# A change to a kernel

A Trainium2 kernel in raw Bass. Each change is traced through the code before it is run; then its result is given, and at the end why.

## The inputs

From the reference program:

~~~python
D_MODEL = 1024
BATCH = 1
SEQ = 512
DEPTH = 1
D_RNN = D_MODEL
RNN_HEADS = 8
RNN_BLOCK = D_RNN // RNN_HEADS
RNN_CONV = 4
RG_C = 8.0
ATT_HEADS = 8
HEAD_DIM = 128
ATT_WIDTH = ATT_HEADS * HEAD_DIM
Q_BLOCK = 128
D_FF = 3 * D_MODEL
FFN_CONV = 3
EPS = 1e-6
IN_SPLITS = (D_RNN, D_RNN, ATT_WIDTH, ATT_WIDTH, ATT_WIDTH, D_MODEL, D_MODEL)
D_IN = sum(IN_SPLITS)
CHUNK = 64
LEFT_CHUNKS = 8
BAND = LEFT_CHUNKS + 1
EPS_2 = 1e-5
D_FF_2 = 2816
SSD_HEADS = 16
SSD_HEAD_DIM = 64
SSD_INNER = SSD_HEADS * SSD_HEAD_DIM
SSD_GROUPS = 2
SSD_STATE = 128
CONV_WIDTH = 4
CONV_DIM = SSD_INNER + 2 * SSD_GROUPS * SSD_STATE
ATT_HEAD_DIM = 64
ATT_INNER = ATT_HEADS * ATT_HEAD_DIM
MAX_REL = 256
MIX_WIDTH = SSD_INNER + ATT_INNER
PROJ_DIM = SSD_INNER + CONV_DIM + SSD_HEADS + 3 * ATT_INNER
_drawn_inputs = setup_inputs
def setup_inputs(seed=0):
    out = dict(first_inputs(seed))
    for name, value in second_inputs(seed + 1).items():
        if name != "x":
            out[name + "_2"] = value
    return out
def setup_inputs(seed=0):
    import zlib
    import numpy as np
    out = dict(_drawn_inputs(seed))
    spreads = {}
    factors = {'conv_b': 4.909,
     'rg_ba': 37.598,
     'rg_bx': 8.0,
     'q_norm_g': 8.0,
     'k_norm_g': 8.0,
     'ffn_conv_b': 8.0,
     'ffn1_norm_2': 7.065,
     'mix_norm_2': 11.895,
     'conv_b_2': 29.282,
     'ssd_norm_2': 121.722,
     'rel_bias_2': 36.23,
     'ffn2_norm_2': 30.112,
     'final_norm_2': 22.394,
     'd_skip_2': 64.0}
    for name, (base, spread) in spreads.items():
        noise = np.random.default_rng([zlib.crc32(name.encode()), seed]).standard_normal(out[name].shape)
        drawn = base * np.exp(spread * noise) if base else spread * noise
        out[name] = __import__('jax').numpy.asarray(drawn.astype(out[name].dtype))
    for name, factor in factors.items():
        out[name] = (out[name] * factor).astype(out[name].dtype)
    return out
~~~

## The kernel

This version passes the check below. Parts that the changes do not touch are left out, as marked.

~~~python
import numpy as np
import concourse.bass as bass
from concourse import mybir
from contextlib import ExitStack
F32 = mybir.dt.float32
F32R = mybir.dt.float32r
BF16 = mybir.dt.bfloat16
ACT = mybir.ActivationFunctionType
ALU = mybir.AluOpType
AX = mybir.AxisListType
P = 128
S = 512
D = 1024
KD = D // P
HEADS = 8
NJ1 = 3 * D // P
NJ2 = 2816 // P
NT = S // P
RING = 4
BLOCKS = 8
UNIT = BLOCKS * P
ARENA_COLS = 26 * S + 264
EPS1 = 1e-6
EPS2 = 1e-5
NEG = -1e30
SEG_OFF = [0, 512, 1024, 896]
SEG_BANK = [(0, 0), (1, 0), (2, 0), (1, 384)]
SEG_W = [S - P * i for i in range(NT)]
BANK_PART = [(0, 512, 0), (1, 512, 512), (2, 256, 1024)]
TRI = 1280
U_ADA = 0
U_HEAD = U_ADA + RING
HEAD_UNITS = 12
U_OUT1 = U_HEAD + HEADS * HEAD_UNITS
U_UP1 = U_OUT1 + 8
U_DN1 = U_UP1 + 2 * NJ1
U_UPA = U_DN1 + 24
U_DNA = U_UPA + 2 * NJ2
U_BC = U_DNA + 24
U_PAIR = U_BC + 5
PAIR_UNITS = 8
U_OUT2 = U_PAIR + 4 * PAIR_UNITS
U_UPB = U_OUT2 + 12
U_DNB = U_UPB + 2 * NJ2
N_UNITS = U_DNB + 24
ADA_FIRST = 16
ADA_BY_PE = (1, 4, 6, 9, 12, 14)
ADA_BY_DVE = tuple(_c for _c in range(ADA_FIRST) if _c not in ADA_BY_PE)
N_FIRST = len(ADA_BY_DVE)
SPLIT_BEFORE = {U_HEAD: 0}
for _from, _to, _n in ((U_HEAD, U_OUT1, 7 * HEADS), (U_OUT1, U_UP1, 8), (U_UP1, U_DN1, 2 * NJ1),
                       (U_DN1, U_UPA, 24), (U_UPA, U_DNA, 2 * NJ2), (U_DNA, U_BC, 24), (U_BC, U_PAIR, 5),
                       (U_PAIR, U_OUT2, 28), (U_OUT2, U_UPB, 12), (U_UPB, U_DNB, 2 * NJ2)):
    SPLIT_BEFORE[_to] = SPLIT_BEFORE[_from] + _n
Q, K, ADA0, V, ADA1, XR, ADA2, YR, ADA3, GA, GATES, GB = range(HEAD_UNITS)
HEAD_SPLIT = {Q: (0, 0), K: (1, 1), V: (2, 0), XR: (3, 1), YR: (4, 0), GA: (5, 1), GB: (6, 0),
              HEAD_UNITS + Q: (7, 0), HEAD_UNITS + K: (8, 1)}
HEAD_ADA = (ADA0, ADA1, ADA2, ADA3)
BIAS = 7
def split_at(base, loc):
    if base == U_HEAD:
        n, slot = HEAD_SPLIT[loc]
        return SPLIT_BEFORE[base] + n, slot
    if base == U_PAIR and loc > BIAS:
        return SPLIT_BEFORE[base] + loc - 1, (base + loc) % 2
    return SPLIT_BEFORE[base] + loc, (base + loc) % 2
def per_iteration(base, stride):
    return 7 if base in (U_HEAD, U_PAIR) else stride
POOL_TILES = 3
POOL_LOW = {8: 0, 24: 3, 32: 6, 40: 9, 48: 12}
LOW = {0: 0, 8: 8, 16: 13, 24: 21, 32: 26, 40: 31, 48: 36}
VEC_SIZES = [("c", 8), ("ada_b", 48), ("norm1_g", 8), ("conv_w", 32), ("conv_b", 8), ("rg_ba", 8),
# ... lines 73 to 76 left out
VEC = {}
# ... lines 78 to 81 left out
N_VEC = _at
def program(nc, xt_in, vec_in, ada_in, stream, out):
    ctx = ExitStack()
    with ctx:
        def sb(name, shape, dt=F32):
            return ctx.enter_context(nc.sbuf_tensor(name, shape, dt))
        def sem(name):
            return ctx.enter_context(nc.semaphore(name))
        XT = sb("XT", [P, KD * S])
        HH = sb("HH", [P, KD * S], F32R)
        HL = sb("HL", [P, KD * S], F32R)
        with ExitStack() as hidden:
            FH = hidden.enter_context(nc.sbuf_tensor("FH", [P, NJ1 * S], F32R))
            FL = hidden.enter_context(nc.sbuf_tensor("FL", [P, NJ1 * S], F32R))
        with ExitStack() as mixers:
            ARENA = mixers.enter_context(nc.sbuf_tensor("ARENA", [P, ARENA_COLS], F32))
            MIX = mixers.enter_context(nc.sbuf_tensor("MIX", [P, KD * S], F32))
            MH = mixers.enter_context(nc.sbuf_tensor("MH", [P, 4 * S], F32R))
            ML = mixers.enter_context(nc.sbuf_tensor("ML", [P, 4 * S], F32R))
            PARTS = mixers.enter_context(nc.sbuf_tensor("PARTS", [P, 2 * TRI], F32R))
        region = ctx.enter_context(nc.sbuf_tensor("region", [P, 2 * NJ1 * S], F32))
        ring = sb("ring", [P, RING, UNIT])
        WH = sb("WH", [P, 2, UNIT], F32R)
        WL = sb("WL", [P, 2, UNIT], F32R)
        vec = sb("vec", [P, N_VEC])
        MOD = sb("MOD", [P, 48])
# ... lines 108 to 115 left out
        ADA = sb("ADA", [P, 4 * P])
# ... lines 117 to 120 left out
        ones = sb("ones", [P, P])
# ... lines 122 to 129 left out
        SS = sb("SS", [P, S])
        SQ = sb("SQ", [P, S])
        RT = sb("RT", [P, S])
        RS = sb("RS", [P, S])
        TG = sb("TG", [P, 2, S])
        CG = sb("CG", [P, 2, S])
        CV = sb("CV", [P, 2, S])
        def arena():
            at = [0]
            def take(n):
                at[0] += n
                assert at[0] <= ARENA_COLS, at[0]
                return ARENA[:, at[0] - n:at[0]]
            return take
        def mixer1_tiles():
            t = arena()
            d = {n: t(S) for n in "QR QSQ KR KSQ RQ RK VT GY SGA SGB XC RG IG AD TH M2 IX HS YA YB".split()}
            d.update(QN=d["QR"], KN=d["KR"], RSQ=d["RQ"], RSK=d["RK"], A2=d["M2"], ML=d["M2"], U=d["IX"])
            d["XR"] = t(S + 4)[:, 0:S + 3]
            d["PH"], d["PL"] = PARTS[:, 0:TRI], PARTS[:, TRI:2 * TRI]
            for n in ("AZ", "AT"):
                d[n] = t(TRI)
            d["EZ"] = d["LP"] = d["PP"] = d["AZ"]
            d["VF"] = d["AZ"][:, 0:S]
            return d
# ... lines 155 to 187 left out
        bank = [ctx.enter_context(nc.psum_tensor(f"bank{b}", [P, S], F32)) for b in range(8)]
        def v(name, k=0, n=1):
            return vec[:, VEC[name] + k:VEC[name] + k + n]
        def vd(name, k):
            return vec[:, bass.ds(k + VEC[name], 1)]
        def tile_of(T, m):
            return T[:, m * S:(m + 1) * S] if isinstance(m, int) else T[:, bass.ds(m * S, S)]
        def first_unit(col):
            return ring[:, col, :] if col < RING else ARENA[:, (col - RING) * UNIT:(col - RING + 1) * UNIT]
        def seg_bank(first, i, lo=0):
            b, c = SEG_BANK[i]
            return bank[first[b]][:, c + lo:c + SEG_W[i]]
# ... lines 200 to 223 left out
        res_done = sem("res_done")
        sq_done = sem("sq_done")
        ss_done = sem("ss_done")
        ss_clear = sem("ss_clear")
        ms_done = sem("ms_done")
        rt_done = sem("rt_done")
        rc_done = sem("rc_done")
        dg_done = sem("dg_done")
        rs_done = sem("rs_done")
        h_mul = sem("h_mul")
        h_add = sem("h_add")
        up_act = sem("up_act")
        ff_done = sem("ff_done")
        N_RES = 6
        names = ("q_evac k_evac v_evac v_tr xr_evac q_ms k_ms rq_done rk_done rsq rsk qn_done kn_done "
                 "gy_done conv_done z_done absz_done ez_done lnp_done p_done ph_done pl_done s_done att_done pv_done "
                 "sga_done sgb_done r_mm i_mm rg_sig ig_sig a_dec th_dec a2_done m2_done mult_done "
                 "ix_done u_done scan_done ya_done yb_done mix_done").split()
        q = {n: sem("m1_" + n) for n in names}
        cgv_act = sem("cgv_act")
        cg_dve = sem("cg_dve")
        cv_dve = sem("cv_dve")
        names = ("bc_conv bc_tap bc_silu dt_z dt_abs dt_exp dt_ln dt_sp dt_la cs_done tr_dt tr_evac "
                 "g_mm g_evac g_mask xs_conv xs_tap xs_silu xs_tr xd_done sel_done csb_done "
                 "dd_done ed_done mm_done y_mm y_skip z_silu yz_done yss_done qk_evac v_evac v_tr pv_mm "
                 "s_mm s_add s_max s_neg s_exp s_rec s_nrm t_mm t_evac o_high o_low "
                 "yms yrt yrc ydg yrs ynorm").split()
        r = {n: sem("m2_" + n) for n in names}
        block = ctx.enter_context(nc.Block())
        @block.sync
        def _(sp):
            sp.dma_start(vec[:, :], vec_in).then_inc(vec_in_s, 16)
            for u in range(RING):
                sp.dma_start(ring[:, u, :], stream[u]).then_inc(arrived[u], 16)
            for i in range((ADA_FIRST - RING) // 2):
                if i == 1:
                    sp.dma_start(XT[:, :], xt_in).then_inc(x_in_s, 16)
                two = slice(2 * i * UNIT, 2 * (i + 1) * UNIT)
                sp.dma_start(ARENA[:, two], ada_in[:, two]).then_inc(ada_arrived[i], 16)
            def next_unit(base, loc, i, stride):
                u = base + loc + RING
                src = stream[u] if isinstance(i, int) else stream[bass.ds(i * stride + u, 1)].rearrange("a p n -> (a p) n")
                sp.dma_start(ring[:, u % RING, :], src).then_inc(arrived[u % RING], 16)
            def after_split(base, loc, i=0, stride=0):
                sp.wait_ge(w_low, i * per_iteration(base, stride) + (split_at(base, loc)[0] + 1))
                next_unit(base, loc, i, stride)
            def all_split(base, units, body=4):
                with sp.Fori(0, units // body) as i:
                    for j in range(body):
                        after_split(base, j, i, body)
            for col in range(RING):
                if col in ADA_BY_DVE:
                    sp.wait_ge(ada_mul, ADA_BY_DVE.index(col) + 1)
                else:
                    sp.wait_ge(unit_done, col + 1)
                next_unit(U_ADA, col, 0, 0)
            with sp.Fori(0, HEADS) as h:
# ... lines 281 to 300 left out
            for k in range(0, KD, 2):
                sp.wait_ge(h_mul, 8 * (N_RES - 1) + k + 2)
                sp.dma_start(out[:, k * S:(k + 2) * S], XT[:, k * S:(k + 2) * S]).then_inc(out_s, 16)
            sp.wait_ge(out_s, 16 * KD // 2)
        @block.gpsimd
        def _(pool):
            n = [0]
            def step(ins):
                n[0] += 1
                ins.then_inc(pool_step, 1)
                pool.wait_ge(pool_step, n[0])
            def keep(t, cmp, fill, pattern, mult, base=0):
                step(nc.gpsimd.affine_select(out=t, in_=t, compare_op=cmp, fill=fill, base=base,
                                             pattern=pattern, channel_multiplier=mult))
# ... lines 315 to 330 left out
            def split(base, loc, n, i=0, stride=0, per=0):
                u = base + loc
                slot = split_at(base, loc)[1]
                pool.wait_ge(w_high, i * per + (n + 1))
                nc.gpsimd.tensor_tensor(WL[:, slot, :], ring[:, u % RING, :], WH[:, slot, :].bitcast(F32),
                                        ALU.subtract).then_inc(w_low, 1)
            def split_units(first, end):
                start = U_OUT1 if first < U_PAIR else U_OUT2
                loops = (end - first) // 4
                if loops > 1:
                    with pool.Fori(0, loops) as i:
                        for j in range(4):
                            split(start, first - start + j, SPLIT_BEFORE[start] + first - start + j, i, 4, 4)
                else:
                    loops = 0
                for u in range(first + 4 * loops, end):
                    split(start, u - start, SPLIT_BEFORE[start] + u - start)
            def lows(before):
                for k in range(POOL_TILES):
                    pool.wait_ge(h_high, before + k + 1)
                    nc.gpsimd.tensor_tensor(tile_of(HL, k), tile_of(MIX, k), tile_of(HH, k).bitcast(F32),
                                            ALU.subtract).then_inc(pool_low, 1)
# ... lines 353 to 365 left out
            GS = mixer2_tiles()["GS"]
# ... lines 367 to 388 left out
        def _(pe):
            mm = nc.tensor.matmul
            def unit_wait(base, loc, i=0, stride=0):
                u = base + loc
                pe.wait_ge(arrived[u % RING], 16 * (u // RING + 1) + i * (16 * (stride // RING)))
            def blk(base, loc, b, n=1):
                return ring[:, (base + loc) % RING, b * P:(b + n) * P]
            def part(W, base, loc, b):
                return W[:, split_at(base, loc)[1], b * P:(b + 1) * P]
            def split_wait(base, loc, i=0, per=0):
                pe.wait_ge(w_low, i * per + (split_at(base, loc)[0] + 1))
            def low_wait(before, k):
                if before in POOL_LOW and k < POOL_TILES:
                    pe.wait_ge(pool_low, POOL_LOW[before] + k + 1)
                else:
                    pe.wait_ge(h_low, LOW[before] + k + 1 - (POOL_TILES if before in POOL_LOW else 0))
            def product(out_ap, base, loc, xh, xl, n, start=True, stop=True, ready=None):
                for k in range(n):
                    if ready is not None:
                        pe.wait_ge(h_high, ready + k + 1)
                    mm(out_ap, part(WL, base, loc, k), xh(k), start=(start and k == 0), stop=False)
                    mm(out_ap, part(WH, base, loc, k), xh(k), start=False, stop=False)
                for k in range(n):
                    if ready is not None:
                        low_wait(ready, k)
                    last = mm(out_ap, part(WH, base, loc, k), xl(k), start=False, stop=(stop and k == n - 1))
                return last
            def project(out_ap, base, loc, i=0, stride=0, ready=None):
                split_wait(base, loc, i, per_iteration(base, stride))
                product(out_ap, base, loc, lambda k: tile_of(HH, k), lambda k: tile_of(HL, k), KD,
                        ready=ready).then_inc(unit_done, 1)
            def token_sums(b):
                for t in range(NT):
                    last = mm(bank[b][:, t:t + 1], SS[:, t * P:(t + 1) * P], ones[:, 0:1], start=True, stop=True)
                return last
            def spread(b):
                return mm(bank[b][:, :], ones[:, :], RT[:, :], start=True, stop=True)
            def sum_squares(n):
                pe.wait_ge(ss_done, 8 * (n + 1))
                token_sums(7).then_inc(ms_done, 1)
                pe.wait_ge(dg_done, n + 1)
                spread(7).then_inc(rs_done, 1)
            def ada(col, n, i=0, per=0):
                pe.wait_ge(ada_sum, i * per + (n + 1))
                mm(bank[6][:, bass.ds(col, 1)], ADA[:, (n % 4) * P:(n % 4 + 1) * P], ones[:, 0:1],
                   start=True, stop=True).then_inc(unit_done, 1)
            pe.wait_ge(consts, 1)
            pe.wait_ge(vec_in_s, 16)
            for col in range(ADA_FIRST):
                if col in ADA_BY_DVE:
                    n = ADA_BY_DVE.index(col)
                    pe.wait_ge(ada_sum, n + 1)
                    last = mm(bank[6][:, col:col + 1], ADA[:, (n % 4) * P:(n % 4 + 1) * P], ones[:, 0:1], start=True, stop=True)
                else:
                    if col < RING:
                        unit_wait(U_ADA, col)
                    else:
                        pe.wait_ge(ada_arrived[(col - RING) // 2], 16)
                    for k in range(KD):
                        last = mm(bank[6][:, col:col + 1], first_unit(col)[:, k * P:(k + 1) * P], v("c", k),
                                  start=(k == 0), stop=(k == KD - 1))
                last.then_inc(unit_done if col < RING else ada_col, 1)
                if col == 10:
                    pe.wait_ge(sum0_done, KD - 1)
                    token_sums(7).then_inc(ms_done, 1)
            pe.wait_ge(dg_done, 1)
            spread(7).then_inc(rs_done, 1)
            M = mixer1_tiles()
            def head_q(h, ready):
                project(bank[0][:, :], U_HEAD, Q, h, HEAD_UNITS, ready=ready)
            def head_rest(h):
                def proj(b, loc):
                    project(bank[b][:, :], U_HEAD, loc, h, HEAD_UNITS)
                pe.wait_ge(q["rg_sig"], h + 1)
                proj(1, K)
# ... lines 464 to 467 left out
                pe.wait_ge(q["q_evac"], 2 * h + 2)
                mm(bank[0][:, :], ones[:, :], M["QSQ"], start=True, stop=True).then_inc(q["q_ms"], 1)
                pe.wait_ge(q["k_evac"], 2 * h + 2)
                mm(bank[1][:, :], ones[:, :], M["KSQ"], start=True, stop=True).then_inc(q["k_ms"], 1)
                pe.wait_ge(q["yb_done"], h + 1)
                proj(7, XR)
# ... lines 474 to 494 left out
                pe.wait_ge(q["rk_done"], h + 1)
                mm(bank[1][:, :], blk(U_HEAD, GATES, 0), M["XC"], start=True, stop=True).then_inc(q["r_mm"], 1)
                pe.wait_ge(q["gy_done"], h + 1)
                mm(bank[5][:, :], blk(U_HEAD, GATES, 1), M["XC"], start=True, stop=True).then_inc(unit_done, 1)
                pe.wait_ge(q["rq_done"], h + 1)
                proj(0, GB)
# ... lines 501 to 511 left out
            def head_out(h):
                pe.wait_ge(q["att_done"], 3 * h + 3)
                pe.wait_ge(q["sga_done"], h + 1)
                for i in range(NT):
                    last = mm(bank[7][:, i * P:S], M["VT"][:, i * P:(i + 1) * P],
                              M["AT"][:, SEG_OFF[i]:SEG_OFF[i] + SEG_W[i]], start=(i == 0), stop=(i == NT - 1))
                last.then_inc(q["pv_done"], 1)
# ... lines 519 to 530 left out
            def ffn(u_up, u_dn, nj, before, n_res, conv, ready):
                with pe.Fori(0, nj // 2) as i:
                    for jl in range(2):
                        if conv:
                            pe.wait_ge(cg_dve, i * 4 + (2 * jl + 2))
                        else:
                            pe.wait_ge(up_act, i * 2 + (before + jl + 1))
                        project(bank[2 * jl][:, :], u_up, 2 * jl, i, 4, ready=None if jl else ready)
                        if conv:
                            pe.wait_ge(cv_dve, i * 4 + (2 * jl + 2))
                        else:
                            pe.wait_ge(ff_done, i * 2 + (before + jl + 1))
                        project(bank[2 * jl + 1][:, :], u_up, 2 * jl + 1, i, 4)
                with pe.Fori(0, 2) as i:
                    for m in range(4):
                        pe.wait_ge(res_done, i * 4 + (8 * n_res + m - 3))
                        for n in range(3):
                            if m == 0:
                                pe.wait_ge(ff_done, 2 + before + min((n + 1) * BLOCKS, nj))
                            split_wait(u_dn, 3 * m + n, i, 12)
                            product(bank[4 + m][:, :], u_dn, 3 * m + n,
                                    lambda k: tile_of(FH, n * BLOCKS + k), lambda k: tile_of(FL, n * BLOCKS + k),
                                    min(BLOCKS, nj - n * BLOCKS), n == 0, n == 2).then_inc(unit_done, 1)
# ... lines 554 to 558 left out
            N = mixer2_tiles()
# ... lines 560 to 563 left out
            def g_product(g):
                for i in (0, 1, 3, 2):
                    last = mm(seg_bank((0, 1, 2), i), N["BT"][:, g * S + i * P:g * S + (i + 1) * P],
                              N["CT"][:, g * S + i * P:(g + 1) * S], start=(i != 3), stop=True, skip_group_check=True)
                last.then_inc(r["g_mm"], 1)
# ... lines 569 to 584 left out
            def pair(t, is_last):
                def proj(b, loc):
                    project(bank[b][:, :], U_PAIR, loc, t, PAIR_UNITS)
                def source_rows(a, b):
                    pe.wait_ge(r["xs_silu"], 2 * t + a + 1)
                    for i in range(NT):
                        last = nc.tensor.transpose(bank[b][:, i * P:(i + 1) * P], N["XS"][a][:, i * P:(i + 1) * P], ident[:, :])
                    last.then_inc(r["xs_tr"], 1)
                def spread_cs(a, hh, b):
                    pe.wait_ge(r["sel_done"], 4 * t + 2 * a + hh + 1)
                    pe.wait_ge(r["cs_done"], 3)
                    mm(bank[b][:, :], N["SELH"][:, hh * P:(hh + 1) * P], N["CSH"], start=True, stop=False)
                    mm(bank[b][:, :], N["SELH"][:, hh * P:(hh + 1) * P], N["CSL"], start=False, stop=True).then_inc(r["csb_done"], 1)
                def head_y(a, hh, b):
                    pe.wait_ge(r["mm_done"], 4 * t + 2 * a + hh + 1)
                    for i in range(NT):
                        last = mm(bank[b][hh * 64:(hh + 1) * 64, i * P:S], N["XD"][a][:, i * P + hh * 64:i * P + (hh + 1) * 64],
                                  N[f"ED{hh}"][:, SEG_OFF[i]:SEG_OFF[i] + SEG_W[i]], start=(i == 0), stop=(i == NT - 1))
                    last.then_inc(r["y_mm"], 1)
# ... lines 604 to 615 left out
                def turn(hh):
                    pe.wait_ge(r["s_nrm"], 8 * t + 4 * hh + 4)
                    for j in range(NT):
                        for i in range(j, NT):
                            b, c = SEG_BANK[j]
                            b = (5, 6, 0)[b]
                            at = SEG_OFF[3 - i] + j * P
                            last = nc.tensor.transpose(bank[b][:, c + (i - j) * P:c + (i - j + 1) * P],
                                                       N["SC"][:, at:at + P], ident[:, :])
                    last.then_inc(r["t_mm"], 1)
                def values(hh):
                    pe.wait_ge(r["t_evac"], 6 * t + 3 * hh + 6)
                    for j in range(NT):
                        last = mm(bank[7][hh * 64:(hh + 1) * 64, j * P:S], N["V2"][:, j * P + hh * 64:j * P + (hh + 1) * 64],
                                  N["PT"][:, SEG_OFF[j]:SEG_OFF[j] + SEG_W[j]], start=(j == 0), stop=(j == NT - 1))
                    last.then_inc(r["pv_mm"], 1)
# ... lines 632 to 663 left out
                if is_last:
                    pe.wait_ge(r["yss_done"], 8)
                    token_sums(4).then_inc(r["yms"], 1)
                    turn(1)
                    pe.wait_ge(r["ydg"], 1)
                    spread(4).then_inc(r["yrs"], 1)
                else:
                    proj(3, 8)
# ... lines 672 to 698 left out
                        last.then_inc(unit_done, 1)
                    elif k == 11:
                        last.then_inc(r["yms"], 1)
            sum_squares(4)
            ffn(U_UPB, U_DNB, NJ2, NJ1 + NJ2, 5, False, 48)
            sum_squares(5)
        @block.scalar
        def _(act):
            A = nc.scalar.activation
            def norm(n, eps):
                A(sqrt_scratch[:, :], one[:, :], ACT.Sqrt)
                act.wait_ge(ms_done, n + 1)
                A(RS[:, 0:NT], bank[7][:, 0:NT], ACT.Sqrt, bias=eps[:, :], scale=1.0 / D).then_inc(rt_done, 1)
            def weight_high(base, loc, i=0, stride=0):
                u = base + loc
                act.wait_ge(arrived[u % RING], i * (16 * (stride // RING)) + 16 * (u // RING + 1))
                A(WH[:, split_at(base, loc)[1], :], ring[:, u % RING, :], ACT.Copy).then_inc(w_high, 1)
            def weights_only(base, units, body=4):
                with act.Fori(0, units // body) as i:
                    for j in range(body):
                        act.wait_ge(unit_done, i * body + (base + j + 1))
                        weight_high(base, j + 2, i, body)
            def high(n, col=None):
                for k in range(KD):
                    act.wait_ge(h_mul, 8 * n + k + 1)
                    if col is None:
                        A(tile_of(HH, k), tile_of(MIX, k), ACT.Copy).then_inc(h_high, 1)
                    else:
                        A(tile_of(HH, k), tile_of(MIX, k), ACT.Identity, bias=MOD[:, col + k:col + k + 1]).then_inc(h_high, 1)
            def high_of_mix(done, before):
                for k in range(KD):
                    act.wait_ge(done, before + k + 1)
                    A(tile_of(HH, k), tile_of(MIX, k), ACT.Copy).then_inc(h_high, 1)
            for s_, by in ((up_act, 2), (q["rg_sig"], 1), (q["ig_sig"], 1), (r["t_evac"], 3)):
                act.sem_inc(s_, by)
# ... lines 734 to 737 left out
            act.wait_ge(prep_a, 1)
            A(lam_t[:, 8:16], lam_t[:, 0:8], ACT.Exp, scale=-1.0).then_inc(prep_a, 1)
            act.wait_ge(prep_a, 2)
            A(lam_t[:, 16:24], lam_t[:, 8:16], ACT.Ln, bias=one[:, :]).then_inc(prep_a, 1)
            A(aneg[:, :], v("a_log_2"), ACT.Exp).then_inc(prep_a, 1)
            act.wait_ge(consts, 1)
# ... lines 744 to 746 left out
            for k in range(KD):
                A(tile_of(MIX, k), tile_of(XT, k), ACT.Square).then_inc(sq0_done, 1)
            norm(0, eps1)
            weight_high(U_HEAD, 0)
# ... lines 751 to 753 left out
            M = mixer1_tiles()
            with act.Fori(0, HEADS) as h:
                def finished(loc):
                    act.wait_ge(unit_done, h * HEAD_UNITS + (U_HEAD + loc + 1))
# ... lines 758 to 768 left out
                act.wait_ge(q["q_ms"], h + 1)
                A(M["RQ"], bank[0][:, :], ACT.Sqrt, bias=eps1[:, :], scale=1.0 / P).then_inc(q["rq_done"], 1)
                act.wait_ge(q["k_ms"], h + 1)
                A(M["RK"], bank[1][:, :], ACT.Sqrt, bias=eps1[:, :], scale=1.0 / P).then_inc(q["rk_done"], 1)
                finished(XR)
                A(M["XR"][:, 3:3 + S], bank[7][:, :], ACT.Copy).then_inc(q["xr_evac"], 1)
# ... lines 775 to 783 left out
                act.wait_ge(q["absz_done"], 3 * h + 3)
                A(M["EZ"], M["AZ"], ACT.Exp, scale=-1.0).then_inc(q["ez_done"], 1)
                act.wait_ge(q["ez_done"], h + 1)
                A(M["LP"], M["EZ"], ACT.Ln, bias=one[:, :]).then_inc(q["lnp_done"], 1)
                finished(GA)
                A(M["SGA"], bank[7][:, :], ACT.Sigmoid).then_inc(q["sga_done"], 1)
                act.wait_ge(q["r_mm"], h + 1)
                A(M["RG"], bank[1][:, :], ACT.Sigmoid, bias=vd("rg_ba", h)).then_inc(q["rg_sig"], 1)
                finished(GATES)
                A(M["IG"], bank[5][:, :], ACT.Sigmoid, bias=vd("rg_bx", h)).then_inc(q["ig_sig"], 1)
                act.wait_ge(q["rg_sig"], h + 2)
                A(M["TH"], M["RG"], ACT.Tanh, scale=nc8[:, bass.ds(h, 1)]).then_inc(q["th_dec"], 1)
# ... lines 796 to 828 left out
            def ffn(u_up, before):
                with act.Fori(0, NJ2 // 2) as i:
                    for jl in range(2):
                        act.wait_ge(unit_done, i * 4 + (u_up + 2 * jl + 1))
                        weight_high(u_up, 2 * jl + 2, i, 4)
                        act.wait_ge(ff_done, i * 2 + (before + jl + 1))
                        A(TG[:, jl, :], bank[2 * jl][:, :], ACT.Silu).then_inc(up_act, 1)
                        act.wait_ge(unit_done, i * 4 + (u_up + 2 * jl + 2))
                        weight_high(u_up, 2 * jl + 3, i, 4)
                        act.wait_ge(f_tmp, i * 2 + (before + jl + 1))
                        A(tile_of(FH, i * 2 + jl), TG[:, jl, :], ACT.Copy).then_inc(f_high, 1)
# ... lines 840 to 843 left out
            N = mixer2_tiles()
            for n in range(4):
# ... lines 846 to 852 left out
                T = N["BT"] if n < 2 else N["CT"]
# ... lines 854 to 863 left out
            def conv(a, b, loc, t, it=0):
                act.wait_ge(unit_done, it * PAIR_UNITS + (U_PAIR + loc + 1))
                weight_high(U_PAIR, loc + 2, it, PAIR_UNITS)
                act.wait_ge(r["y_skip"], 2 * t + a + 1)
                A(N["XS"][a], bank[b][:, :], ACT.Identity, bias=vd("conv_b_2", t + 4 * a),
                  scale=vd("conv_w_2", t + (3 * 12 + 4 * a))).then_inc(r["xs_conv"], 1)
            def silu(a, t):
                act.wait_ge(r["xs_tap"], 6 * t + 3 * a + 3)
                A(N["XS"][a], N["XS"][a], ACT.Silu).then_inc(r["xs_silu"], 1)
            def silu_z(a, b, t):
                act.wait_ge(r["yz_done"], 2 * t + a + 1)
                A(N["ZS"][a], bank[b][:, :], ACT.Silu).then_inc(r["z_silu"], 1)
            def g_evac(g):
                act.wait_ge(r["g_mm"], g + 1)
                for b, w, at in BANK_PART:
                    A(N["GS"][:, g * TRI + at:g * TRI + at + w], bank[b][:, 0:w], ACT.Copy).then_inc(r["g_evac"], 1)
# ... lines 880 to 890 left out
            def next_q(loc, it=0):
                act.wait_ge(unit_done, it * PAIR_UNITS + (U_PAIR + loc + 1))
                weight_high(U_PAIR, loc + 2, it, PAIR_UNITS)
                A(N["Q2"], bank[4][:, :], ACT.Copy, scale=0.125).then_inc(r["qk_evac"], 1)
            next_q(2)
            def pair(t, is_last):
                def finished(loc):
                    act.wait_ge(unit_done, t * PAIR_UNITS + (U_PAIR + loc + 1))
                def decay(a, hh):
                    act.wait_ge(r["dd_done"], 16 * t + 8 * a + 4 * hh + 4)
                    A(N[f"ED{hh}"], N[f"ED{hh}"], ACT.Exp).then_inc(r["ed_done"], 1)
                def soften(hh):
                    act.wait_ge(r["s_neg"], 2 * t + hh + 1)
                    for i in range(NT):
                        at, w = SEG_OFF[3 - i], (i + 1) * P
                        A(N["SC"][:, at:at + w], N["SC"][:, at:at + w], ACT.Exp, bias=N["nmx"][:, i:i + 1],
                          accum_out=N["sm"][:, i:i + 1]).then_inc(r["s_exp"], 1)
                def turned(hh):
                    act.wait_ge(r["t_mm"], 2 * t + hh + 1)
                    for b, w, at in BANK_PART:
                        A(N["PT"][:, at:at + w], bank[(5, 6, 0)[b]][:, 0:w], ACT.Copy).then_inc(r["t_evac"], 1)
# ... lines 912 to 931 left out
                if is_last:
                    act.wait_ge(r["yms"], 1)
                    A(RS[:, 0:NT], bank[4][:, 0:NT], ACT.Sqrt, bias=eps2[:, :], scale=1.0 / D).then_inc(r["yrt"], 1)
                    turned(1)
                else:
# ... lines 937 to 943 left out
                act.wait_ge(r["pv_mm"], 2 * t + 2)
                A(tile_of(MH, t), bank[7][:, :], ACT.Copy).then_inc(r["o_high"], 1)
            with act.Fori(0, 3) as t:
                pair(t, False)
# ... lines 948 to 961 left out
        def _(dve):
            V = nc.vector
            TT = V.tensor_tensor
            def STT(out_ap, in0, scalar, in1, op0, op1):
                return V.scalar_tensor_tensor(out=out_ap, in0=in0, scalar=scalar, in1=in1, op0=op0, op1=op1)
            def clear_ss(n):
                V.memset(SS[:, :], 0.0).then_inc(ss_clear, 1)
                dve.wait_ge(ss_clear, n)
            def squares(x, at, sem_ss=ss_done):
                dve.wait_ge(sem_ss, at)
                TT(SQ[:, :], x, x, ALU.mult).then_inc(sq_done, 1)
            def low(k, before, x, shift=None):
                dve.wait_ge(h_high, before + k + 1)
                high = tile_of(HH, k).bitcast(F32)
                if shift is None:
                    TT(tile_of(HL, k), x, high, ALU.subtract).then_inc(h_low, 1)
                else:
                    STT(tile_of(HL, k), x, shift(k), high, ALU.add, ALU.subtract).then_inc(h_low, 1)
            def inverse_diagonal(recip_done, count, diag_done):
                V.reciprocal(RS[:, NT:2 * NT], RS[:, 0:NT]).then_inc(recip_done, 1)
                dve.wait_ge(recip_done, count)
                TT(RT[:, :].rearrange("p (i m) -> p i m", m=P), ident[:, :].unsqueeze(1).to_broadcast([P, NT, P]),
                   RS[:, NT:2 * NT].unsqueeze(2).to_broadcast([P, NT, P]), ALU.mult).then_inc(diag_done, 1)
            def inverse(n):
                dve.wait_ge(rt_done, n + 1)
                inverse_diagonal(rc_done, n + 1, dg_done)
            def norm(n, gain, before, shift=None):
                if n:
                    inverse(n)
                dve.wait_ge(rs_done, n + 1)
                for k in range(KD):
                    STT(tile_of(MIX, k), tile_of(XT, k), gain(k), bank[7][:, :], ALU.mult, ALU.mult).then_inc(h_mul, 1)
                for k in range(POOL_TILES if before in POOL_LOW else 0, KD):
                    low(k, before, tile_of(MIX, k), shift)
            def low_of_mix(before):
                for k in range(POOL_TILES, KD):
                    low(k, before, tile_of(MIX, k))
            def residual(n, first_unit, per, gate, banks, one_more=None):
                clear_ss(CLEAR[n])
                with dve.Fori(0, 2) as i:
                    for m in range(4):
                        dve.wait_ge(unit_done, i * (4 * per) + (first_unit + per * (m + 1)))
                        x = tile_of(XT, i * 4 + m)
                        g = gate(i * 4 + m)
                        STT(x, bank[banks + m][:, :], g, x, ALU.mult, ALU.add).then_inc(res_done, 1)
                        dve.wait_ge(res_done, i * 4 + (8 * n + m + 1))
                        TT(SQ[:, :], x, x, ALU.mult).then_inc(sq_done, 1)
                        dve.wait_ge(sq_done, i * 4 + (SQ_BEFORE[n] + m + 1))
                        TT(SS[:, :], SS[:, :], SQ[:, :], ALU.add).then_inc(ss_done, 1)
                        dve.wait_ge(ss_done, i * 4 + (8 * n + m + 1))
            CLEAR = [0, 1, 2, 3, 5, 6]
            SQ_BEFORE = [0, 8, 16, 24, 40, 48]
            for s_, by in ((ff_done, 2), (cg_dve, 4), (cv_dve, 4), (q["yb_done"], 1), (r["y_skip"], 2), (r["yz_done"], 2), (r["xd_done"], 1),
                          (r["o_low"], 1)):
                dve.sem_inc(s_, by)
            M = mixer1_tiles()
            V.memset(eps1[:, :], EPS1)
            V.memset(eps2[:, :], EPS2)
            V.memset(zero[:, :], 0.0)
            V.memset(one[:, :], 1.0).then_inc(prep_v, 1)
            for s_ in (res_done, sq_done, ss_done):
                dve.sem_inc(s_, 8)
            dve.wait_ge(vec_in_s, 16)
            def ada(unit, n, i=0, per=0):
                TT(TG[:, :, :].rearrange("p a n -> p (a n)").rearrange("p (k m) -> p k m", m=P),
                   unit.rearrange("p (k m) -> p k m", m=P),
                   v("c", 0, KD).unsqueeze(2).to_broadcast([P, KD, P]), ALU.mult).then_inc(ada_mul, 1)
                dve.wait_ge(ada_mul, i * per + (n + 1))
                V.tensor_reduce(ADA[:, (n % 4) * P:(n % 4 + 1) * P],
                                TG[:, :, :].rearrange("p a n -> p (a n)").rearrange("p (k m) -> p m k", m=P),
                                AX.X, ALU.add).then_inc(ada_sum, 1)
                dve.wait_ge(ada_sum, i * per + (n + 1))
            for n, col in enumerate(ADA_BY_DVE):
# ... lines 1035 to 1040 left out
                if col < RING:
                    dve.wait_ge(arrived[col], 16)
                else:
                    dve.wait_ge(ada_arrived[(col - RING) // 2], 16)
                ada(first_unit(col), n)
            dve.wait_ge(prep_a, 4)
# ... lines 1047 to 1059 left out
            dve.wait_ge(mod_done, 1)
            STT(G1[:, :], MOD[:, 8:16], one[:, :], v("norm1_g", 0, KD), ALU.add, ALU.mult).then_inc(prep_v, 1)
            dve.wait_ge(prep_v, 8)
            norm(0, lambda k: G1[:, k:k + 1], 0, lambda k: MOD[:, k:k + 1])
            with dve.Fori(0, HEADS) as h:
                def head_ada(j):
                    u = U_HEAD + HEAD_ADA[j]
                    dve.wait_ge(arrived[u % RING], h * (16 * (HEAD_UNITS // RING)) + 16 * (u // RING + 1))
                    ada(ring[:, u % RING, :], N_FIRST + j, h, 4)
# ... lines 1069 to 1072 left out
                dve.wait_ge(q["rsq"], h + 1)
                STT(M["QN"], M["QR"], qg[:, :], M["RSQ"], ALU.mult, ALU.mult).then_inc(q["qn_done"], 1)
                dve.wait_ge(q["rk_done"], h + 1)
                V.reciprocal(M["RSK"], M["RK"]).then_inc(q["rsk"], 1)
                dve.wait_ge(q["rsk"], h + 1)
                STT(M["KN"], M["KR"], v("k_norm_g"), M["RSK"], ALU.mult, ALU.mult).then_inc(q["kn_done"], 1)
                dve.wait_ge(q["xr_evac"], h + 1)
                V.tensor_scalar(M["XC"], M["XR"][:, 0:S], vd("conv_w", h), vd("conv_b", h), ALU.mult, ALU.add).then_inc(q["conv_done"], 1)
                for k in range(1, 4):
                    dve.wait_ge(q["conv_done"], 4 * h + k)
                    STT(M["XC"], M["XR"][:, k:k + S], vd("conv_w", h + 8 * k), M["XC"], ALU.mult, ALU.add).then_inc(q["conv_done"], 1)
                dve.wait_ge(q["lnp_done"], h + 1)
                for b, w, at in BANK_PART:
                    STT(M["PP"][:, at:at + w], bank[2 + b][:, 0:w], zero[:, :], M["LP"][:, at:at + w], ALU.max, ALU.add).then_inc(q["p_done"], 1)
                dve.wait_ge(q["ph_done"], h + 1)
                TT(M["PL"], M["PP"], M["PH"].bitcast(F32), ALU.subtract).then_inc(q["pl_done"], 1)
# ... lines 1089 to 1093 left out
                dve.wait_ge(q["a2_done"], h + 1)
                STT(M["M2"], M["A2"], one[:, :], M["TH"], ALU.add, ALU.mult).then_inc(q["m2_done"], 1)
                dve.wait_ge(q["conv_done"], 4 * h + 4)
                dve.wait_ge(q["ig_sig"], h + 2)
# ... lines 1098 to 1138 left out
            def ffn(u_up, before):
                with dve.Fori(0, NJ2 // 2) as i:
                    for jl in range(2):
                        dve.wait_ge(unit_done, i * 4 + (u_up + 2 * jl + 2))
                        dve.wait_ge(up_act, i * 2 + (2 + before + jl + 1))
                        TT(TG[:, jl, :], TG[:, jl, :], bank[2 * jl + 1][:, :], ALU.mult).then_inc(f_tmp, 1)
                        dve.wait_ge(f_high, i * 2 + (before + jl + 1))
                        TT(tile_of(FL, i * 2 + jl), TG[:, jl, :], tile_of(FH, i * 2 + jl).bitcast(F32), ALU.subtract).then_inc(ff_done, 1)
# ... lines 1147 to 1149 left out
            N = mixer2_tiles()
# ... lines 1151 to 1166 left out
            def taps(a, b, t):
                dve.wait_ge(r["xs_conv"], 2 * t + a + 1)
                for k in (1, 2, 3):
                    STT(N["XS"][a][:, k:S], bank[b][:, 0:S - k], vd("conv_w_2", t + ((3 - k) * 12 + 4 * a)),
                        N["XS"][a][:, k:S], ALU.mult, ALU.add).then_inc(r["xs_tap"], 1)
                    dve.wait_ge(r["xs_tap"], 6 * t + 3 * a + k)
            def select(a, hh, t, reused=True):
                if reused:
                    dve.wait_ge(r["csb_done"], 4 * t + 2 * a + hh - 1)
                V.tensor_copy(N["SELH"][:, hh * P:(hh + 1) * P],
                              ident[:, bass.ds(t * 2 + (8 * a + hh), 1)].to_broadcast([P, P])).then_inc(r["sel_done"], 1)
# ... lines 1178 to 1183 left out
            def pair(t, is_last):
                def with_dt(a, b):
                    dve.wait_ge(r["xs_tr"], 2 * t + a + 1)
                    dtt = N["DTT"].rearrange("p (i h) -> p i h", h=16)[:, :, bass.ds(t * 2 + 8 * a, 2)]
                    TT(N["XD"][a].rearrange("p (i h c) -> p i h c", i=NT, h=2),
                       bank[b][:, :].rearrange("p (i h c) -> p i h c", i=NT, h=2),
                       dtt.unsqueeze(3).to_broadcast([P, NT, 2, 64]), ALU.mult).then_inc(r["xd_done"], 1)
                def distance(a, hh, b):
                    n = 4 * t + 2 * a + hh
                    dve.wait_ge(r["csb_done"], n + 1)
                    for i in range(NT):
                        V.tensor_scalar(N[f"ED{hh}"][:, SEG_OFF[i]:SEG_OFF[i] + SEG_W[i]], bank[b][:, i * P:S],
                                        N["CST"][:, bass.ds(t * 2 + (i * 16 + 8 * a + hh), 1)], 0.0,
                                        ALU.subtract, ALU.min).then_inc(r["dd_done"], 1)
                def times_g(a, hh):
                    dve.wait_ge(r["ed_done"], 4 * t + 2 * a + hh + 1)
                    dve.wait_ge(r["g_mask"], 4 * a + 4)
                    TT(N[f"ED{hh}"], N[f"ED{hh}"], N["GS"][:, a * TRI:(a + 1) * TRI], ALU.mult).then_inc(r["mm_done"], 1)
                def skip(a):
                    n = 2 * t + a
                    dve.wait_ge(r["y_mm"], 2 * n + 2)
                    dve.wait_ge(r["xs_silu"], n + 1)
                    STT(N["YY"], N["XS"][a], vd("d_skip_2", t + 4 * a), bank[2][:, :], ALU.mult, ALU.add).then_inc(r["y_skip"], 1)
                def gate(a):
                    n = 2 * t + a
                    dve.wait_ge(r["y_skip"], n + 3)
                    dve.wait_ge(r["z_silu"], n + 1)
                    y = tile_of(MIX, t + 4 * a)
                    TT(y, N["YY"], N["ZS"][a], ALU.mult).then_inc(r["yz_done"], 1)
                    dve.wait_ge(r["yz_done"], n + 3)
                    TT(SQ[:, :], y, y, ALU.mult).then_inc(sq_done, 1)
                    dve.wait_ge(sq_done, n + 33)
                    TT(SS[:, :], SS[:, :], SQ[:, :], ALU.add).then_inc(r["yss_done"], 1)
                    dve.wait_ge(r["yss_done"], n + 1)
                def biased_max(hh):
# ... lines 1219 to 1233 left out
                def normalise(hh):
                    dve.wait_ge(r["s_exp"], 8 * t + 4 * hh + 4)
                    V.reciprocal(N["rsm"], N["sm"]).then_inc(r["s_rec"], 1)
                    dve.wait_ge(r["s_rec"], 2 * t + hh + 1)
                    for i in range(NT):
                        at, w = SEG_OFF[3 - i], (i + 1) * P
                        V.tensor_scalar(N["SC"][:, at:at + w], N["SC"][:, at:at + w], N["rsm"][:, i:i + 1], None,
                                        ALU.mult).then_inc(r["s_nrm"], 1)
# ... lines 1242 to 1265 left out
                def ssd_norm(tiles):
                    for k in tiles:
                        STT(tile_of(MIX, k), tile_of(MIX, k), v("ssd_norm_2", k), bank[4][:, :], ALU.mult, ALU.mult).then_inc(r["ynorm"], 1)
                if is_last:
                    dve.wait_ge(r["yrt"], 1)
# ... lines 1271 to 1275 left out
                dve.wait_ge(r["o_high"], t + 1)
                TT(tile_of(ML, t), bank[7][:, :], tile_of(MH, t).bitcast(F32), ALU.subtract).then_inc(r["o_low"], 1)
                if is_last:
                    ssd_norm(range(2, KD))
            with dve.Fori(0, 3) as t:
                pair(t, False)
            pair(3, True)
            low_of_mix(40)
            clear_ss(CLEAR[4])
            for m in range(KD):
                if m % 2:
                    dve.wait_ge(unit_done, U_OUT2 + 12 * (m + 1) // BLOCKS)
                else:
                    dve.wait_ge(r["yms"], m // 2 + 2)
                x = tile_of(XT, m)
                STT(x, bank[m % 4][:, :], one[:, :], x, ALU.mult, ALU.add).then_inc(res_done, 1)
                dve.wait_ge(res_done, 8 * 4 + m + 1)
                TT(SQ[:, :], x, x, ALU.mult).then_inc(sq_done, 1)
                dve.wait_ge(sq_done, SQ_BEFORE[4] + m + 1)
                TT(SS[:, :], SS[:, :], SQ[:, :], ALU.add).then_inc(ss_done, 1)
                dve.wait_ge(ss_done, 8 * 4 + m + 1)
            norm(4, lambda k: v("ffn2_norm_2", k), 48)
            ffn(U_UPB, NJ1 + NJ2)
            residual(5, U_DNB, 3, lambda m: 0.5, 4)
            inverse(5)
            dve.wait_ge(rs_done, 6)
            for k in range(KD):
                STT(tile_of(XT, k), tile_of(XT, k), v("final_norm_2", k), bank[7][:, :], ALU.mult, ALU.mult).then_inc(h_mul, 1)
def _blocks(w):
    k, m = w.shape
    return w.reshape(k // P, P, m // P, P).transpose(2, 0, 1, 3).reshape(-1, P, P)
def _units(blocks):
    pad = -len(blocks) % BLOCKS
    if pad:
        blocks = np.concatenate([blocks, np.zeros((pad, P, P), np.float32)])
    return blocks.reshape(-1, BLOCKS, P, P).transpose(0, 2, 1, 3).reshape(-1, P, UNIT)
def _down(w, nj):
    b = _blocks(w).reshape(KD, nj, P, P)
    full = np.zeros((KD, 3 * BLOCKS, P, P), np.float32)
    full[:, :nj] = b
    return _units(full.reshape(-1, P, P))
# ... lines 1317 to 1337 left out
    def ffn2(n):
        both = np.stack([_units(_blocks(w[f"ffn{n}_w_gate_2"])), _units(_blocks(w[f"ffn{n}_w_up_2"]))], 1)
        return [both.reshape(-1, P, UNIT), _down(w[f"ffn{n}_w_down_2"], NJ2)]
# ... lines 1341 to 1348 left out
    bias = w["rel_bias_2"][:, rel]
# ... lines 1350 to 1358 left out
    def cols(x):
        return x.reshape(-1, P).T
# ... lines 1361 to 1368 left out
def kernel(**inputs):
    import concourse.bacc as _bacc
    from concourse.bass_utils import run_bass_kernel_spmd as _run
    arrays = lay_out(inputs)
    nc = _bacc.Bacc("TRN2", target_bir_lowering=False, num_devices=1)
    args = [nc.dram_tensor("in_" + n, a.shape, F32, kind="ExternalInput").ap() for n, a in arrays.items()]
    out = nc.dram_tensor("result", (P, KD * S), F32, kind="ExternalOutput").ap()
    program(nc, *args, out)
    got = _run(nc, [{"in_" + n: a for n, a in arrays.items()}], core_ids=[0]).results[0]["result"]
    return np.ascontiguousarray(got.reshape(P, KD, S).transpose(2, 1, 0).reshape(1, S, D))
~~~

## The check

Each version is built for the chip and then run in the instruction-level simulator with its race detector on. The run must end, and the outputs must be finite and agree with the reference within bounds. A version can fail by a data race, a semaphore race, a deadlock, NaN or inf, wrong values, a read of memory that it has not written, or a refusal by the build. The simulator fills memory that was never written with NaN and refuses most reads of bytes that still belong to an earlier tile.

## Change 1, to the kernel above

~~~diff
--- before.py
+++ after.py
@@ -44,7 +44,7 @@
 U_DNB = U_UPB + 2 * NJ2
 N_UNITS = U_DNB + 24
 ADA_FIRST = 16
-ADA_BY_PE = (1, 4, 6, 9, 12, 14)
+ADA_BY_PE = (1, 4, 7, 10, 13)
 ADA_BY_DVE = tuple(_c for _c in range(ADA_FIRST) if _c not in ADA_BY_PE)
 N_FIRST = len(ADA_BY_DVE)
 SPLIT_BEFORE = {U_HEAD: 0}
@@ -235,6 +235,8 @@
         up_act = sem("up_act")
         ff_done = sem("ff_done")
         N_RES = 6
+        SQ_BEFORE = [0, 8, 16, 24, 40, 48]
+        SS_BEFORE = [0] + [8 + 6 * n for n in range(N_RES - 1)]
         names = ("q_evac k_evac v_evac v_tr xr_evac q_ms k_ms rq_done rk_done rsq rsk qn_done kn_done "
                  "gy_done conv_done z_done absz_done ez_done lnp_done p_done ph_done pl_done s_done att_done pv_done "
                  "sga_done sgb_done r_mm i_mm rg_sig ig_sig a_dec th_dec a2_done m2_done mult_done "
@@ -256,7 +258,7 @@
             for u in range(RING):
                 sp.dma_start(ring[:, u, :], stream[u]).then_inc(arrived[u], 16)
             for i in range((ADA_FIRST - RING) // 2):
-                if i == 1:
+                if i == 3:
                     sp.dma_start(XT[:, :], xt_in).then_inc(x_in_s, 16)
                 two = slice(2 * i * UNIT, 2 * (i + 1) * UNIT)
                 sp.dma_start(ARENA[:, two], ada_in[:, two]).then_inc(ada_arrived[i], 16)
@@ -424,8 +426,14 @@
             def spread(b):
                 return mm(bank[b][:, :], ones[:, :], RT[:, :], start=True, stop=True)
             def sum_squares(n):
-                pe.wait_ge(ss_done, 8 * (n + 1))
-                token_sums(7).then_inc(ms_done, 1)
+                pe.wait_ge(ss_done, SS_BEFORE[n] + 6)
+                for i, T in enumerate((SS[:, :], CG[:, 0, :], CG[:, 1, :])):
+                    if i:
+                        pe.wait_ge(sq_done, SQ_BEFORE[n] + 4 * i)
+                    for t in range(NT):
+                        last = mm(bank[7][:, t:t + 1], T[:, t * P:(t + 1) * P], ones[:, 0:1],
+                                  start=(i == 0 and t == 0), stop=(i == 2), skip_group_check=True)
+                last.then_inc(ms_done, 1)
                 pe.wait_ge(dg_done, n + 1)
                 spread(7).then_inc(rs_done, 1)
             def ada(col, n, i=0, per=0):
@@ -448,7 +456,7 @@
                         last = mm(bank[6][:, col:col + 1], first_unit(col)[:, k * P:(k + 1) * P], v("c", k),
                                   start=(k == 0), stop=(k == KD - 1))
                 last.then_inc(unit_done if col < RING else ada_col, 1)
-                if col == 10:
+                if col == 12:
                     pe.wait_ge(sum0_done, KD - 1)
                     token_sums(7).then_inc(ms_done, 1)
             pe.wait_ge(dg_done, 1)
@@ -1005,12 +1013,15 @@
                         g = gate(i * 4 + m)
                         STT(x, bank[banks + m][:, :], g, x, ALU.mult, ALU.add).then_inc(res_done, 1)
                         dve.wait_ge(res_done, i * 4 + (8 * n + m + 1))
+                        if m == 3:
+                            TT(CG[:, i, :] if isinstance(i, int) else CG[:, bass.ds(i, 1), :].rearrange("p a n -> p (a n)"),
+                               x, x, ALU.mult).then_inc(sq_done, 1)
+                            continue
                         TT(SQ[:, :], x, x, ALU.mult).then_inc(sq_done, 1)
                         dve.wait_ge(sq_done, i * 4 + (SQ_BEFORE[n] + m + 1))
                         TT(SS[:, :], SS[:, :], SQ[:, :], ALU.add).then_inc(ss_done, 1)
-                        dve.wait_ge(ss_done, i * 4 + (8 * n + m + 1))
+                        dve.wait_ge(ss_done, i * 3 + (SS_BEFORE[n] + m + 1))
             CLEAR = [0, 1, 2, 3, 5, 6]
-            SQ_BEFORE = [0, 8, 16, 24, 40, 48]
             for s_, by in ((ff_done, 2), (cg_dve, 4), (cv_dve, 4), (q["yb_done"], 1), (r["y_skip"], 2), (r["yz_done"], 2), (r["xd_done"], 1),
                           (r["o_low"], 1)):
                 dve.sem_inc(s_, by)
@@ -1290,10 +1301,13 @@
                 x = tile_of(XT, m)
                 STT(x, bank[m % 4][:, :], one[:, :], x, ALU.mult, ALU.add).then_inc(res_done, 1)
                 dve.wait_ge(res_done, 8 * 4 + m + 1)
+                if m % 4 == 3:
+                    TT(CG[:, m // 4, :], x, x, ALU.mult).then_inc(sq_done, 1)
+                    continue
                 TT(SQ[:, :], x, x, ALU.mult).then_inc(sq_done, 1)
                 dve.wait_ge(sq_done, SQ_BEFORE[4] + m + 1)
                 TT(SS[:, :], SS[:, :], SQ[:, :], ALU.add).then_inc(ss_done, 1)
-                dve.wait_ge(ss_done, 8 * 4 + m + 1)
+                dve.wait_ge(ss_done, SS_BEFORE[4] + m + 1 - m // 4)
             norm(4, lambda k: v("ffn2_norm_2", k), 48)
             ffn(U_UPB, NJ1 + NJ2)
             residual(5, U_DNB, 3, lambda m: 0.5, 4)
~~~

### Trace

1. The diff, in order.
- `ADA_BY_PE` goes from six columns to (1, 4, 7, 10, 13). `ADA_BY_DVE` becomes (0, 2, 3, 5, 6, 8, 9, 11, 12, 14, 15) and `N_FIRST` goes from 10 to 11. Touches the `ADA` slots n % 4, bank 6, `ada_mul`, `ada_sum`, `unit_done`, `ada_col`.
- `SQ_BEFORE` moves out to the program's top; `SS_BEFORE` = [0, 8, 14, 20, 26, 32] is new.
- The `XT` load is issued at i == 3 instead of 1.
- `sum_squares` sums three sources (`SS`, `CG[:, 0]`, `CG[:, 1]`) into bank 7 columns 0 to 3, with waits on `ss_done` and `sq_done`.
- The first token sum on the PE follows column 12 instead of column 10.
- `residual` writes the square of tiles 3 and 7 into `CG` and skips their `SS` add; the `ss_done` wait values change.
- The unrolled residual 4 gets the same treatment.

2. First-column schedule. On the PE, columns 0, 2 and 3 are still DVE columns and column 1 is still a PE column, so the Sync queue's waits for col < RING keep their numbers. DVE indices 0 to 10 use slots 0,1,2,3,0,1,2,3,0,1,2. `head_ada` continues with `N_FIRST + j` = 11 to 14 in head 0, stepping 4 per head, so `ada_mul` in head 1 starts at 4 + 12 = 16, after 15. The slot-reuse waits of these columns are in lines 1035 to 1040, which are left out. What is printed counts consistently.

3. Can the PE stall at column 12? It waits `sum0_done` ≥ 7. Column 12 is DVE index 8. The DVE's last two columns, indices 9 and 10, reuse the slots of indices 5 and 6, which are columns 8 and 9, both consumed by the PE before that wait. Slot reuse therefore gives no cycle. The waits themselves are in left-out lines.

4. The `XT` load. It has its own semaphore `x_in_s`, and the ARENA pieces keep theirs. Only its issue position changes, and the sync queue waits for nothing between these DMAs. That closes it.

5. `ss_done` counts. The DVE starts it with `sem_inc(s_, 8)`. Residual 1 waits i*3 + 8 + m + 1: 9, 10, 11, then 12, 13, 14. The PE waits `SS_BEFORE[1] + 6` = 14. Residual 2 ends at 20 and residual 3 at 26. Residual 4 waits 27, 28, 29 for m = 0 to 2, then 26 + 5 - 1 = 30, 31, 32 for m = 4 to 6. Residual 5 ends at 38. All are reachable and exact.

6. `sq_done` counts. Each residual still adds 8. Residual 1 makes 9 to 12, then 13 to 16; the PE waits 12 for `CG[:, 0]` and 16 for `CG[:, 1]`. The gate squares take 33 to 40, which matches `SQ_BEFORE[4]` = 40. In residual 4 the `CG` writes bring it to 44 and 48; in residual 5 to 52 and 56. The DVE's next wait, for 13 in residual 1, needs the unwaited increment to 12 as well, and the Trainium skill's PSUM page says the VectorE queue is strict FIFO. The counts hold.

7. The new operand `CG[:, bass.ds(i, 1), :].rearrange("p a n -> p (a n)")` gives [P, 512], equal in shape to `x`, and merges a dimension of count 1. It is SBUF fp32 on VectorE, a legal operand. Inside `Fori`, `continue` only skips a Python step of the unrolled `m` loop.

8. Bank 7 accumulation. Only i == 0, t == 0 has start=True. Does column 1 then add to stale data? The Trainium skill's PSUM page says the first such matmul clears the written bits of the whole 2 KiB bank over the quadrants written, here all four. Columns 1 to 3 find clear bits and overwrite; the rounds i = 1 and 2 then add. The arithmetic is right provided nothing else is using the bank.

9. Is anything else using it? The old PE wait was `pe.wait_ge(ss_done, 8 * (n + 1))`, met only after the add for tile 7, hence after the residual STT of tile 7. The new first wait is `SS_BEFORE[n] + 6`, met by the add for tile 6. Take n = 5, called as `residual(5, U_DNB, 3, lambda m: 0.5, 4)`. With banks = 4, tile 7 (i = 1, m = 3) is read by `STT(x, bank[banks + m][:, :], g, x, ...)`, that is from bank 7. The PE's `ffn` put it there: `product(bank[4 + m][:, :], ...)` with m = 3.

10. The two queues side by side.
- DVE: tile 6 add increments `ss_done` to 38; wait 38; wait `unit_done` for tile 7; STT reads bank 7, columns 0 to 511; `res_done`; then the square into `CG[:, 1]`, `sq_done` to 56.
- PE: the last down product into bank 7 increments `unit_done`; `sum_squares(5)` waits `ss_done` ≥ 38; matmul start=True writes bank 7 column 0, then columns 1 to 3; only after these four does it wait `sq_done` ≥ 52.

The wait of 52 concerns tile 3 and is already met. The wait that would cover tile 7's STT is the one for 56, before i = 2, which comes after eight matmuls into bank 7.

11. Does another edge order the STT before those writes? The PE's own `res_done` wait, `i * 4 + (8 * n_res + m - 3)`, at i = 1, m = 3 and n_res = 5 is 44, which covers tile 3's read only. The PE meets no wait on tile 7's `res_done` (48) before `sum_squares`. The STT and the matmuls both become ready from the tile-6 increment, once the tile-7 product exists. Bank 7 is read and written with no order between them. The PSUM page calls that same-bank overlap a collision, and the overwritten columns 0 to 3 could also corrupt tile 7.

12. The same overlap exists for each FFN whose residual uses banks 4 to 7. The PE's `ffn` always writes bank 4 + m, so the earlier FFN residuals are exposed too, although their calls are left out. Residual 4 uses `bank[m % 4]`, banks 0 to 3, and does not collide in this way.

13. `CG` reuse. The conv FFN's `CG` lines are left out. On the DVE, `rs_done` follows the PE's reads of `CG`, and rewrites by the next residual come after it. From residual 4 to residual 5 that closes.

14. Weighing. The counters are all consistent, so no deadlock is expected. The unordered bank 7 access is structural, and a race detector should report it at an FFN residual before output values are compared. Wrong values are the secondary outcome. The forecast is a data race on bank 7.

Verdict before the run: it fails with a data race (chance of passing: 4 in 100).

### Result

The version failed with a data race.

~~~text
PsumBankConflict: PSUM bank conflict (core 0): DVE READ(bank7) and the earlier PE WRITE(bank7) both use PSUM bank 7, partitions 0-31, and nothing orders them: the earlier instruction is PE instruction #3693 and engine DVE is only synchronized with PE instructions through #3685.
Prior Instruction I-2038 :  PE Matmult out=[dt.float32@bank7_set+3:[[512, 128], [1, 1]]] in=[dt.float32@ones_set:[[128, 128], [1, 1]], dt.float32@CG_set+384:[[1024, 128], [1, 128]]] start_tensor_calc=False stop_tensor_calc=False tile_size=(128, 128) tile_position=(0, 0) 
Current Instruction I-5933 : DVE TensorScalarPtr out=[dt.float32@XT_set:R[DVE_tmp_5931][[4096, 128], [1, 512]]] in=[dt.float32@bank7_set:[[512, 128], [1, 512]], dt.float32@MOD_set:R[DVE_tmp_5938][[48, 128], [1, 1]], dt.float32@XT_set:R[DVE_tmp_5931][[4096, 128], [1, 512]]] op0=AluOpType.mult reverse0=False op1=AluOpType.add reverse1=False apply_transpose=False is_tensor_scalar_addr=False is_scalar_tensor_tensor=True is_tensor_tensor_scan=False negate_second_output=False  update:S[res_done]++1
~~~

## Trying a fix

Steps 9 to 11 found this. PE #3693 is the eighth `sum_squares` matmul (`CG+384`, bank 7 column 3), and DVE is synchronized only through #3685, just before the eight. A repair that keeps the sums in bank 7 must order all eight after tile 7's STT, whose `res_done` count is `8 * n + 8`.

~~~diff
--- before.py
+++ after.py
@@ -427,4 +427,5 @@
                 return mm(bank[b][:, :], ones[:, :], RT[:, :], start=True, stop=True)
             def sum_squares(n):
+                pe.wait_ge(res_done, 8 * n + 8)
                 pe.wait_ge(ss_done, SS_BEFORE[n] + 6)
                 for i, T in enumerate((SS[:, :], CG[:, 0, :], CG[:, 1, :])):
~~~

`res_done` starts at 8 and gains 8 per residual, so the new wait is met exactly by tile 7's STT, up to 48 for residual 5. That STT needs only products already issued by the PE, so no cycle arises. The sums stay split over `SS` and `CG`. The remaining risk is a fault hidden behind this one, likely in left-out uses of `CG` by the conv FFN, or in the three-source accumulation, whose values have not been compared yet. Chance of passing: 90 in 100.

The patched version passed the check.

The pass confirms that the `res_done` wait cures the fault: all twelve sum matmuls follow tile 7's STT. It gives up overlapping the first eight with that STT, though they may still overlap tile 7's square. Residual 4 uses banks 0 to 3, so this fault did not require the wait there. The `ss_done` wait is now redundant, since the DVE meets that count before tile 7's STT. The patched version was not run on a chip.

## Why change 1 failed

Two engines that use one PSUM bank in the same quadrant need an order between them; the Trainium skill's PSUM page gives this rule and reports errors and wrong data on a collision. Before the change, `8 * (n + 1)` on `ss_done` was met only by tile 7's add, which follows its STT. Even without overlap in time, columns 0 to 3 could be overwritten before the read, so a chip could be harmed as well; this was not run on one.

The trace in hindsight. The forecast was right. Steps 9 to 11 decided it, and they hold; the worked example was residual 5, whose gate is 0.5, while the message shows a `MOD` gate, so it comes from another residual. The call of that residual is left out. Step 12 extends the argument to the earlier FFN residuals, but the printed lines do not show which residual the message names.

Steps 2, 3 and 13 leaned on left-out waits. The patched version keeps the column schedule, the counters, the merged `CG` operand and the single-start accumulation, so its pass settles those doubts for the simulator. The second outcome named, overwritten columns 0 to 3, comes from the same missing order, which the patched version supplies.

To carry over. When a wait is lowered so that a reduction can start before the last tile, check which other accesses the old count ordered, above all the last tile's read of the PSUM bank that the reduction writes.
